# A change to a kernel

A Trainium2 kernel in raw Bass. Each change is traced through the code before it is run; then its result is given, and at the end why.

## The inputs

From the reference program:

~~~python
D_MODEL = 1024
BATCH = 1
SEQ = 1024
DEPTH = 1
N_ATTN_HEADS = 8
HEAD_DIM = 64
ATTN_WIDTH = N_ATTN_HEADS * HEAD_DIM
CONV_GROUPS = 8
CONV_WIDTH = 512
CONV_K = 3
D_FF = 4 * D_MODEL
PLE_DIM = 256
Q_BLOCK = 128
EPS = 1e-6
SPLIT_SIZES = (ATTN_WIDTH, ATTN_WIDTH, ATTN_WIDTH, CONV_WIDTH, CONV_WIDTH, CONV_WIDTH, D_MODEL, D_MODEL)
SPLIT_POINTS = tuple(int(v) for v in np.cumsum(SPLIT_SIZES)[:-1])
D_IN = sum(SPLIT_SIZES)
DEPTH_2 = 2
N_MEM = 256
BLOCK_Q = 128
MIX_WIDTH = D_MODEL
MEM_WIDTH = D_MODEL // 4
MAIN_WIDTH = MIX_WIDTH - MEM_WIDTH
MEM_HEADS = 4
MEM_DIM = MEM_WIDTH // MEM_HEADS
MLA_V = 64
MLA_HEADS = MAIN_WIDTH // MLA_V
MLA_NOPE = 64
MLA_ROPE = 32
MLA_QK = MLA_NOPE + MLA_ROPE
Q_LORA = 384
KV_LORA = 256
ROPE_THETA = 10000.0
MAX_POS_OFFSET = 4096
FOX_DIM = 64
FOX_HEADS = MAIN_WIDTH // FOX_DIM
N_A = (DEPTH_2 + 1) // 2
N_B = DEPTH_2 // 2
A_IN = Q_LORA + KV_LORA + MLA_ROPE + MEM_WIDTH + MIX_WIDTH
_drawn_inputs = setup_inputs
def setup_inputs(seed=0):
    out = dict(first_inputs(seed))
    for name, value in second_inputs(seed + 1).items():
        if name != "x":
            out[name + "_2"] = value
    return out
def setup_inputs(seed=0):
    import zlib
    import numpy as np
    out = dict(_drawn_inputs(seed))
    spreads = {}
    factors = {'g_ple': 8.0,
     'norm_pre_2': 5.145,
     'norm_post_2': 7.744,
     'mem_norm_2': 8.0,
     'q_norm_a_2': 8.0,
     'kv_norm_a_2': 8.0}
    for name, (base, spread) in spreads.items():
        noise = np.random.default_rng([zlib.crc32(name.encode()), seed]).standard_normal(out[name].shape)
        drawn = base * np.exp(spread * noise) if base else spread * noise
        out[name] = __import__('jax').numpy.asarray(drawn.astype(out[name].dtype))
    for name, factor in factors.items():
        out[name] = (out[name] * factor).astype(out[name].dtype)
    return out
~~~

## The kernel

This version passes the check below. Parts that the changes do not touch are left out, as marked.

~~~python
from contextlib import ExitStack
import numpy as np
import concourse.bass as bass
from concourse import mybir
F32 = mybir.dt.float32
F32R = mybir.dt.float32r
I32 = mybir.dt.int32
ALU = mybir.AluOpType
ACT = mybir.ActivationFunctionType
AX = mybir.AxisListType
P = 128
S = 1024
D = 1024
KT = D // P
HALF = 512
N_MEM = 256
# ... lines 17 to 19 left out
FF = 4 * D
FF_CHUNK = 256
# ... lines 22 to 29 left out
C_ID, C_ONE, C_TRI, C_REST = 0, 128, 256, 384
# ... lines 31 to 35 left out
V_PRE, V_POST, V_MLP, V_POSTMLP, V_PLE = 0, 8, 16, 24, 32
# ... lines 37 to 47 left out
class Tally:
    def __init__(self):
        self.counts = {}
    def now(self, what):
        return self.counts.get(what if isinstance(what, str) else id(what), 0)
    def take(self, what, k=1):
        before = self.now(what)
        self.counts[what if isinstance(what, str) else id(what)] = before + k
        return before
    def next(self, what, k=1):
        return self.take(what, k) + k
def program(nc, wall, vecs, consts, xt, pt, memt, pos, spill_x, spill_o, spill_out, spill_gate, out):
    ctx = ExitStack()
    def sb(name, shape, dt):
        return ctx.enter_context(nc.sbuf_tensor(name, shape, dt))
    def sem(name):
        return ctx.enter_context(nc.semaphore(name))
# ... lines 65 to 70 left out
    zero_r = sb("zero_r", [P, P], F32R)
# ... lines 72 to 75 left out
    with nc.sbuf_tensor("xold_t", [P, KT, S], F32) as xold_t, nc.sbuf_tensor("z_t", [P, KT, S], F32) as z_t:
# ... lines 77 to 84 left out
    rt, rs = (small[:, 0:8], small[:, 32:40]), small[:, 8:16]
    nm, rsum, rinv = (small[:, a:a + 4] for a in (20, 24, 28))
    region = nc.sbuf_base
    def at(unit, name, shape, dt, extra=0):
        with ExitStack() as s:
            if unit or extra:
                s.enter_context(nc.sbuf_tensor(name + "_below", [P, unit * UNIT // 4 + extra // 4], F32))
            t = s.enter_context(nc.sbuf_tensor(name, shape, dt))
        return t
    assert region + UNITS * UNIT <= nc.sbuf_usable_end, (region, nc.sbuf_usable_end)
    gate_t = z_t
    ident, ones = con[:, C_ID:C_ID + P], con[:, C_ONE:C_ONE + P]
# ... lines 97 to 103 stand in the diff
    vs = [(at(u, f"v_h{u}", [P, 8, P], F32R), at(u + 1, f"v_l{u}", [P, 8, P], F32R)) for u in (6, 16)]
    vts = [at(u, f"vt{u}", [P, S], F32) for u in (6, 16)]
    op = at(0, "op", [P, 2, S], F32R)
    op_h, op_l = op[:, 0, :], op[:, 1, :]
    zb = [at(18 + i, f"zb{i}", [P, 2, HALF], F32) for i in range(3)]
    pw_l = [at(18 + i, f"pw_l{i}", [P, 2, HALF], F32R) for i in range(3)]
    eb = [at(21 + i, f"eb{i}", [P, 2, HALF], F32) for i in range(3)]
    sp_l = [at(21 + i, f"sp_l{i}", [P, 2, HALF], F32R) for i in range(3)]
    sp_h = [at(24 + i, f"sp_h{i}", [P, 2, HALF], F32R) for i in range(2)]
    pw_h = at(26, "pw_h", [P, 2, HALF], F32R)
# ... lines 114 to 125 left out
    p_t = at(16, "p_t", [P, 2, S], F32)
    p_h, p_l = at(18, "p_h", [P, 2, S], F32R), at(20, "p_l", [P, 2, S], F32R)
    pg = at(22, "pg", [P, S], F32)
# ... lines 129 to 134 stand in the diff
    vm_l = [at(19 + 2 * i, f"vm_l{i}", [P, 2, 2 * P], F32R, 2048) for i in range(2)]
    prob = [[at(16, "prob00", [P, S], F32), at(17, "prob01", [P, S], F32)],
            [at(22, "prob10", [P, S], F32), at(23, "prob11", [P, S], F32)]]
    pt_h = [at(24 + i, f"pt_h{i}", [P, HALF], F32R) for i in range(2)]
    pt_l = [at(24 + i, f"pt_l{i}", [P, HALF], F32R, 2048) for i in range(2)]
    ot = at(26, "ot", [P, S], F32)
# ... lines 141 to 144 left out
    ka_h, ka_l = at(5, "ka_h", [P, S], F32R), at(6, "ka_l", [P, S], F32R)
    kvf = at(7, "kvf", [P, S], F32)
    va_h, va_l = at(15, "va_h", [P, 8, 64], F32R), at(15, "va_l", [P, 8, 64], F32R, 2048)
# ... lines 148 to 154 stand in the diff
    fvt = at(0, "fvt", [P, S], F32)
    a_base, a_head, b_all = at(1, "a_base", [P, S], F32), at(2, "a_head", [P, S], F32R), at(3, "b_all", [P, S], F32R)
    fx, fe, fone = at(4, "fx", [P, S], F32), at(5, "fe", [P, S], F32), at(6, "fone", [P, S], F32)
# ... lines 158 to 161 left out
    aux = ctx.enter_context(nc.psum_tensor("aux", [P, 2, HALF], F32))
    row = aux[:, :, :].rearrange("p a b -> p (a b)")
    ob = ctx.enter_context(nc.psum_tensor("ob", [P, 2, HALF], F32))
    init_in, p_in, m_in, pos_in, xold_in = map(sem, ("init_in", "p_in", "m_in", "pos_in", "xold_in"))
    x_in = [sem(f"x_in{k}") for k in range(KT)]
    raw_in, out_in = [sem(f"raw_in{i}") for i in range(2)], [sem(f"out_in{i}") for i in range(4)]
    ot_out, spill_done, end_out = map(sem, ("ot_out", "spill_done", "end_out"))
    w_high, w_split, slab_begun, work_done = map(sem, ("w_high", "w_split", "slab_begun", "work_done"))
    work_free = [sem(f"work_free{i}") for i in range(2)]
# ... lines 171 to 177 stand in the diff
    tri_done, d_ready, pwh_ready, pwl_ready = map(sem, ("tri_done", "d_ready", "pwh_ready", "pwl_ready"))
    av_done, oh_ready, o_ready = map(sem, ("av_done", "oh_ready", "o_ready"))
    abs_ready, ea_ready, pw_ready, rest_done = map(sem, ("abs_ready", "ea_ready", "pw_ready", "rest_done"))
    z_done, z_free, piece_done, piece_free = map(sem, ("z_done", "z_free", "piece_done", "piece_free"))
    op_left, o_in = map(sem, ("op_left", "o_in"))
    nm_ready, pn_ready, pt_done = map(sem, ("nm_ready", "pn_ready", "pt_done"))
    pth_ready, ptl_ready, oa_done, oa_taken = map(sem, ("pth_ready", "ptl_ready", "oa_done", "oa_taken"))
    table_ready, sin_ready, qn_ready, rope_ready = map(sem, ("table_ready", "sin_ready", "qn_ready", "rope_ready"))
    row_done = sem("row_done")
    ahead_ready, fox_ready = map(sem, ("ahead_ready", "fox_ready"))
    gate_out, gate_in = [sem(f"gate_out{i}") for i in range(2)], sem("gate_in")
    silu_ready = sem("silu_ready")
    block = ctx.enter_context(nc.Block())
    def barrier(eng, t, me):
        eng.drain().then_inc(me, 1)
        n = t.next("end")
        eng.wait_ge(act_end, n)
        eng.wait_ge(dve_end, n)
    SB_UNITS = []
    for pair in range(SB_PAIRS):
        for chunk in range(2):
            for kb in range(4 * chunk + 3, -1, -1):
                first = min(max(kb * P - chunk * HALF, 0), HALF - 256)
                SB_UNITS.append((pair, chunk, kb, first, HALF - first))
# ... lines 202 to 234 left out
    def _(sp):
        sp.dma_start(con[:], consts).then_inc(init_in, 16)
        sp.dma_start(vec[:], vecs).then_inc(init_in, 16)
        for k in range(KT):
            sp.dma_start(x_t[:, k, :], xt[k * P:(k + 1) * P, :]).then_inc(x_in[k], 16)
# ... lines 240 to 248 left out
        for k in range(KT):
            sp.wait_ge(final_ready, k + 1)
            sp.dma_start(out[k * P:(k + 1) * P, :], x_t[:, k, :]).then_inc(end_out, 16)
        sp.wait_ge(end_out, 16 * KT)
    @block.gpsimd
    def _(pool):
        def split(s, slab_words):
# ... lines 256 to 259 left out
            pool.tensor_tensor(wh[:, s, :, :], raw[:, s, :, :], ones.unsqueeze(1).broadcast_to([P, KT, P]), ALU.mult).then_inc(w_high, 1)
# ... lines 261 to 271 left out
    def _(pe):
# ... lines 273 to 285 left out
        def proj(w, sl, ks, rh, rl, n=S, ready=None):
            halves = [(a, min(a + HALF, n)) for a in range(0, n, HALF)]
# ... lines 288 to 298 left out
        def product(ks, rh, rl, n=S, ready=None, sl=None):
            sl = slab() if sl is None else sl
# ... lines 301 to 303 left out
        def transposes(src, n):
            w, slot = work()
            for j in range(n):
# ... lines 307 to 337 stand in the diff
        pe.wait_ge(init_in, 32)
        pe.wait_ge(const_ready, 1)
        norm_stats(KT, S)
        ready = norm_tiles(KT)
        def sb_project(piece, pair):
            if piece == "vt":
                evacuated(t.now("work") - 1)
# ... lines 345 to 347 left out
        def sb_part(step):
# ... lines 349 to 356 left out
            for k in range(a, b):
                if piece == "vt":
                    m = pe.transpose(ps[:, PIECE_SLOT, k * P:(k + 1) * P], vts[pair % 2][:, k * P:(k + 1) * P], ident)
# ... lines 360 to 369 left out
        def logits(u):
            pair, chunk, kb, first, n = SB_UNITS[u]
# ... lines 372 to 382 left out
        def suffix(u, tri):
            first, n = SB_UNITS[u][3:]
# ... lines 385 to 393 left out
        def av(u):
            pair, chunk, kb, first, n = SB_UNITS[u]
            pe.wait_ge(pwl_ready, u + 1)
            if first_of_chunk(u):
                if t.now("chunks") > 0:
                    pe.wait_ge(o_ready, t.now("chunks"))
# ... lines 400 to 443 left out
        t.take(tile_split, CONV_TILES)
        def from_split(ktiles):
            base = t.take(tile_split, ktiles)
            return lambda i: pe.wait_ge(tile_split, base + i + 1)
        ready = from_split(KT)
        with_sums(lambda m: product(range(KT), hh, hl, ready=ready if m == 0 else None))
        norm_row(S)
        split_ready = norm_tiles(KT)
        def ready(k):
            square_sums(k, KT, S)
            split_ready(k)
        nch = FF // FF_CHUNK
        for c in range(nch + 1):
            if c < nch:
# ... lines 458 to 460 left out
                if c == 0:
                    norm_row(S)
            if c > 0:
                b = t.take(tile_split, 2)
                for q in range(2):
                    sl = slab()
# ... lines 467 to 477 stand in the diff
        for q in range(2):
            sl = slab()
            for m in range(4):
                product([2 * m, 2 * m + 1], p_h, p_l, sl=sl, ready=ready)
                ready = None
# ... lines 483 to 493 stand in the diff
        for layer in range(2):
            for j in range(2):
                product(range(KT), m_h, m_l, n=N_MEM, ready=ready)
                ready = None
                if not row_made:
                    norm_row(S)
                    row_made = True
            for j in range(2):
                w = product(range(KT), m_h, m_l, n=N_MEM)
                evacuated(w)
                transposes(mv, 2)
        ready = norm_tiles(KT)
        def attend(heads, pieces, project, q_of, k_of, v_of, rows, keys_of, causal, bias=None):
            def scores(n, qi):
# ... lines 508 to 514 left out
                if bias:
                    if qi == 0:
                        pe.wait_ge(ahead_ready, t.next(ahead_ready))
                    parts.append((bias[0][:, q0:q0 + P], bias[1], P))
                for a, b in widths(keys):
# ... lines 520 to 523 left out
                    if masked:
                        m = pe.matmul(ps[:, slot, b - 256:b], id_r[:, :], neg_r[:, qi, :], start=False, stop=True,
                                      skip_group_check=True)
                m.then_inc(work_done, 1)
            def turn(n, j):
                if j == 0:
                    pe.wait_ge(pn_ready, t.next(pn_ready, 2))
# ... lines 531 to 556 left out
            for now, before, piece, following in attention_steps(heads, pieces):
# ... lines 558 to 562 left out
                for i in range(2):
                    if now is not None:
                        scores(now, i)
# ... lines 566 to 573 left out
        def memory_attention(layer, ready):
            product(range(KT), hh, hl, ready=ready)
            product(range(KT), hh, hl)
            attend(4, MEMORY[layer], lambda piece, group: product(range(KT), hh, hl),
                   lambda h: [q[:, h % 2, :] for q in pads[h // 2]], lambda h: (km_h[layer][:, h // 2, :], km_l[layer][:, h // 2, :]),
                   lambda h, kb: (vm_h[layer][:, kb, h * 64:h * 64 + 64], vm_l[layer][:, kb, h * 64:h * 64 + 64]),
                   P, lambda c: N_MEM, False)
# ... lines 581 to 583 left out
        def output():
            ready = from_split(KT)
            with_sums(lambda m: product(range(KT), y_h, y_l, ready=ready if m == 0 else None))
# ... lines 587 to 596 stand in the diff
        product(range(KT), hh, hl)
        norm_row(S)
        readykv = norm_tiles(2)
        product(range(KT), hh, hl)
        state = {}
        def latent_piece(piece, h):
# ... lines 603 to 605 left out
            elif piece == "kv":
# ... lines 607 to 612 left out
        evacuated(t.now("work") - 1)
# ... lines 614 to 616 left out
        norm_stats(KT, S)
        ready = norm_tiles(KT)
# ... lines 619 to 638 left out
    def _(act):
        t = Tally()
        def work():
            w = t.take("work")
            act.wait_ge(work_done, w + 1)
            return w, w % 2
        def skip(n=1):
            t.take("work", n)
        def evacuated(w):
            act.wait_ge(work_free[w % 2], w // 2 + 1)
        def chain(ins):
            ins.then_inc(act_chain, 1)
            act.wait_ge(act_chain, t.next(act_chain))
        def copy(out_, in_, scale=1.0):
            return act.activation(out_, in_, ACT.Copy, scale=scale)
        def take_out(dst, func=ACT.Copy, n=S, **kw):
            w, slot = work()
            act.activation(dst, ps[:, slot, 0:n], func, **kw).then_inc(work_free[slot], 1)
            return w
        def square(src, n=S):
            i = t.take(sq_used)
# ... lines 660 to 667 stand in the diff
                if ready:
                    ready(k)
                square(src[:, k, :], n)
            roots(n, d)
        def take_out_with_square(dst):
            w, slot = work()
            square(ps[:, slot, :])
            copy(dst, ps[:, slot, :]).then_inc(work_free[slot], 1)
        def norm_tiles(ktiles, n, dst, between=None):
            for k in range(ktiles):
                act.wait_ge(nt_ready, t.next(nt_ready))
                copy(dst[:, k, :], nt[k % 2][:, 0:n]).then_inc(nh_ready, 1)
                if between:
                    between(k)
        def updated():
            base = t.take(upd_ready, KT)
            return lambda i: act.wait_ge(upd_ready, base + i + 1)
# ... lines 685 to 689 left out
        norm_stats(x_t, KT, S, D, lambda k: act.wait_ge(x_in[k], 16))
# ... lines 691 to 706 left out
        for step in range(NU + 4):
# ... lines 708 to 738 left out
            if 0 <= done < NU and SB_UNITS[done][2] == 0:
# ... lines 740 to 745 left out
                copy(op_h[HI, cols], ob[0:64, 1, :]).then_inc(oh_ready, 1)
# ... lines 747 to 771 left out
        act.wait_ge(work_done, t.now("work"))
        act.wait_ge(tile_ready, base + KT)
        act.dma_start(x_t[:, :, :], xt.rearrange("(k p) s -> p k s", p=P)).then_inc(xold_in, 16)
# ... lines 775 to 780 left out
        for k in range(KT):
            updated_tile(k)
            square(x_t[:, k, :])
            act.activation(hh[:, k, :], x_t[:, k, :], ACT.Identity, scale=vcol(V_MLP + k)).then_inc(nh_ready, 1)
        roots(S, D)
        nch = FF // FF_CHUNK
        for c in range(nch + 1):
            if c < nch:
                for j in range(2):
                    w = t.take("work")
                    evacuated(w)
                    chain(act.activation(ff[:, :], fr[:, :], ACT.Square))
                    copy(f_h[c % 2][:, j, :], ff[:, :]).then_inc(high_ready, 1)
            if c == 1:
                for m in range(KT):
                    take_out(y_t[:, m, :])
            elif 1 < c < nch:
                skip(KT)
            elif c == nch:
                for m in range(KT):
                    w = t.take("work")
                    evacuated(w)
                    square(y_t[:, m, :])
        act.dma_start(p_t[:, :, :], pt.rearrange("(k p) s -> p k s", p=P)).then_inc(p_in, 16)
        roots(S, D)
        act.wait_ge(p_in, 16)
        for k in range(2):
            copy(p_h[:, k, :], p_t[:, k, :]).then_inc(high_ready, 1)
        norm_stats(x_t, KT, S, D, updated())
# ... lines 810 to 830 stand in the diff
        norm_tiles(KT, N_MEM, m_h)
        def memory_out(i):
            layer, j = i // 4, i % 2
            if i % 4 < 2:
                w, slot = work()
                copy(km_h[layer][:, j, :], ps[:, slot, 0:N_MEM]).then_inc(high_ready, 1)
            else:
                take_out(mv[:, :], n=N_MEM)
                w, slot = work()
                copy(vm_h[layer][:, :, j * P:(j + 1) * P], ps[:, slot, 0:N_MEM].rearrange("p (k f) -> p k f", k=2)).then_inc(high_ready, 1)
        norm_tiles(KT, S, hh, memory_out)
        def attend(heads, pieces, project, keys_of, tile_of):
            def turned():
                g = t.take("pt")
                act.wait_ge(pt_done, g + 1)
                copy(pt_h[g % 2][:, :], aux[:, g % 2, :]).then_inc(pth_ready, 1)
            for now, before, piece, following in attention_steps(heads, pieces):
                groups = keys_of(before % 4) // 256 if before is not None else 0
                for i in range(2):
                    if i < groups:
                        turned()
                    if now is not None:
                        keys = keys_of(now % 4)
                        w = t.take("work")
                        j = (2 * now + i) % 4
                        act.wait_ge(nm_ready, t.next(nm_ready))
# ... lines 857 to 862 left out
                if before is not None:
# ... lines 864 to 867 left out
                    if c == 0 and h % 2 == 0:
                        if t.now(ot_out) > 0:
                            act.wait_ge(ot_out, t.now(ot_out))
                    copy(ot[rows, c * 256:(c + 1) * 256], ob[0:64, o % 2, 0:256]).then_inc(oa_taken, 1)
                    if c == 3 and h % 2 == 1:
                        act.wait_ge(oa_taken, t.now("oa"))
                        act.dma_start(spill_out[tile_of(h // 2)], ot[:, :]).then_inc(ot_out, 16)
# ... lines 875 to 893 left out
        def gates_from_dram():
            for i in range(2):
                act.wait_ge(gate_out[i], 8 * t.now("gates"))
            act.dma_start(gate_t[:, :, :], spill_gate.rearrange("k p s -> p k s")).then_inc(gate_in, 16)
        def gates_and_output(gates_here):
            barrier(act, t, act_end)
            act.wait_ge(ot_out, t.now(ot_out))
# ... lines 901 to 905 left out
            def residual():
                act.wait_ge(spill_done, spilled[0])
                act.dma_start(xold_t[:, :, :], spill_x).then_inc(xold_in, 16)
# ... lines 909 to 949 left out
        act.activation(trig[HI, :], ang[1][HI, :], ACT.Sin).then_inc(sin_ready, 1)
# ... lines 951 to 962 left out
        def latent_piece(piece, h):
            if piece == "q":
                w, slot = work()
                copy(qf[LO, :], ps[LO, slot, :], SCALE_MLA).then_inc(qn_ready, 1)
                act.wait_ge(rope_ready, t.next(rope_ready))
# ... lines 968 to 979 left out
        ready = updated()
# ... lines 981 to 1010 left out
    def _(dve):
        t = Tally()
        def work():
            w = t.take("work")
            dve.wait_ge(work_done, w + 1)
            return w, w % 2
        def skip(n=1):
            t.take("work", n)
        def evacuated(w):
            dve.wait_ge(work_free[w % 2], w // 2 + 1)
        def link(ins):
            ins.then_inc(dve_chain, 1)
            return t.next(dve_chain)
        def chain(ins):
            dve.wait_ge(dve_chain, link(ins))
        def low(dst, src, hi):
            return dve.tensor_tensor(dst, src, hi.bitcast(F32), ALU.subtract)
        def low_out(dst, hi, slot_src, slot):
            dve.wait_ge(high_ready, t.next(high_ready))
# ... lines 1030 to 1040 stand in the diff
                if k < ktiles:
                    if k >= 2:
                        dve.wait_ge(norm_ready, base + k - 1)
                    dve.scalar_tensor_tensor(out=nt[k % 2][:, 0:n], in0=src[:, k, :], scalar=vcol(gain + k),
                                                 in1=row[:, 0:n], op0=ALU.mult, op1=ALU.mult).then_inc(nt_ready, 1)
                if k > 0:
                    dve.wait_ge(nh_ready, t.next(nh_ready))
                    low(lo[:, k - 1, :], nt[(k - 1) % 2][:, 0:n], hi[:, k - 1, :]).then_inc(norm_ready, 1)
                    if between:
                        between(k - 1)
# ... lines 1051 to 1057 stand in the diff
                if k < KT:
                    now = link(dve.scalar_tensor_tensor(out=ysrc[:, k, :], in0=ysrc[:, k, :], scalar=vcol(gain + k),
                                                        in1=row[:, :], op0=ALU.mult, op1=ALU.mult))
                if k > 0:
                    dve.wait_ge(dve_chain, before)
# ... lines 1063 to 1068 stand in the diff
                dve.memset(q[HI, 0, :].bitcast(F32), 0.0)
                i = dve.memset(q[LO, 1, :].bitcast(F32), 0.0)
            return i
        def q_pair(q_high, q_low):
            w, slot = work()
            dve.wait_ge(high_ready, t.next(high_ready))
            for h, rows in ((0, LO), (1, HI)):
                i = dve.scalar_tensor_tensor(out=q_low[rows, h, :], in0=ps[rows, slot, :], scalar=SCALE_64,
                                             in1=q_high[rows, h, :].bitcast(F32), op0=ALU.mult, op1=ALU.subtract)
            i.then_inc(work_free[slot], 1)
        dve.wait_ge(init_in, 32)
        for dst, c in ((tri_r, C_TRI), (rest_r, C_REST), (id_r, C_ID)):
            dve.tensor_copy(dst[:, :], con[:, c:c + P])
# ... lines 1082 to 1087 stand in the diff
                return
            dve.wait_ge(high_ready, t.next(high_ready))
            if piece == "q":
                q_high, q_low = pads[pair % 2]
                for h, rows in ((0, LO), (1, HI)):
                    i = dve.scalar_tensor_tensor(out=q_low[rows, h, :], in0=ps[rows, slot, :], scalar=SCALE_64,
                                                 in1=q_high[rows, h, :].bitcast(F32), op0=ALU.mult, op1=ALU.subtract)
                i.then_inc(free, 1)
            elif piece == "k":
# ... lines 1097 to 1103 left out
        for step in range(NU + 4):
            a, m, b = step, step - 1, step - 2
            if 0 <= b < NU:
                pair, chunk, kb, first, n = SB_UNITS[b]
                z = zb[b % 3]
                dve.wait_ge(tri_done, b + 1)
                d = dve.tensor_tensor(z[:, :, 0:n], z[:, :, 0:n], aux[:, :, first:first + n], ALU.subtract)
# ... lines 1111 to 1116 left out
            if 0 <= m < NU:
                pair, chunk, kb, first, n = SB_UNITS[m]
# ... lines 1119 to 1145 left out
            if 0 <= done < NU and SB_UNITS[done][2] == 0:
                chunk = SB_UNITS[done][1]
                dve.wait_ge(oh_ready, t.next(oh_ready))
                cols = slice(chunk * HALF, (chunk + 1) * HALF)
                low(op_l[LO, cols], ob[0:64, 0, :], op_h[LO, cols])
                low(op_l[HI, cols], ob[0:64, 1, :], op_h[HI, cols]).then_inc(o_ready, 1)
# ... lines 1152 to 1156 left out
        for j in range(CONV_TILES):
# ... lines 1158 to 1160 left out
            dve.tensor_tensor(cu[:, 2:2 + S], ps[:, slot, :], cc[:, :], ALU.mult).then_inc(work_free[slot], 1)
# ... lines 1162 to 1164 left out
            chain(dve.tensor_scalar(cv[:, :], cu[:, 2:2 + S], vcol(V_CONV + 8 + j), None, ALU.mult))
            for tap in (1, 0):
                chain(dve.scalar_tensor_tensor(out=cv[:, :], in0=cu[:, tap:tap + S], scalar=vcol(V_CONV + 4 * tap + j),
                                               in1=cv[:, :], op0=ALU.mult, op1=ALU.add))
            w, slot = work()
            dve.tensor_tensor(cv[:, :], cv[:, :], ps[:, slot, :], ALU.mult).then_inc(work_free[slot], 1)
            dve.wait_ge(high_ready, t.next(high_ready))
            low(c_l[:, j, :], cv[:, :], c_h[:, j, :]).then_inc(tile_split, 1)
        for m in range(KT):
            wa, wc = t.take("work"), t.take("work")
            w, slot = work()
            evacuated(wa)
            dve.tensor_tensor(ga[:, :], ps[:, slot, :], ga[:, :], ALU.mult).then_inc(work_free[slot], 1)
            w2, slot = work()
            evacuated(wc)
            dve.tensor_tensor(gc[:, :], ps[:, slot, :], gc[:, :], ALU.mult).then_inc(work_free[slot], 1)
            evacuated(w)
            evacuated(w2)
            dve.tensor_tensor(mix_t[:, m, :], ga[:, :], gc[:, :], ALU.add).then_inc(tile_ready, 1)
        for k in range(KT):
# ... lines 1185 to 1196 stand in the diff
        chain(dve.tensor_copy(row_sb[:, :], row[:, :]))
        nch = FF // FF_CHUNK
        t.take(tile_split, CONV_TILES + KT)
        for c in range(nch + 1):
            if c < nch:
                for j in range(2):
                    w, slot = work()
                    dve.scalar_tensor_tensor(out=fr[:, :], in0=ps[:, slot, :], scalar=0.0, in1=row_sb[:, :],
                                             op0=ALU.max, op1=ALU.mult).then_inc(work_free[slot], 1)
                    dve.wait_ge(high_ready, t.next(high_ready))
                    low(f_l[c % 2][:, j, :], ff[:, :], f_h[c % 2][:, j, :]).then_inc(tile_split, 1)
                    t.take(tile_split)
# ... lines 1209 to 1228 stand in the diff
            layer, j = i // 4, i % 2
            if i % 4 < 2:
                w, slot = work()
                low_out(km_l[layer][:, j, :], km_h[layer][:, j, :], ps[:, slot, 0:N_MEM], slot)
            else:
                skip()
                w, slot = work()
                low_out(vm_l[layer][:, :, j * P:(j + 1) * P], vm_h[layer][:, :, j * P:(j + 1) * P],
                        ps[:, slot, 0:N_MEM].rearrange("p (k f) -> p k f", k=2), slot)
        norm_row(S, 1)
        norm_tiles(x_t, KT, S, V_PRE2, hh, hl, memory_out)
        def attend(heads, pieces, project, keys_of, forget=False):
            def maximum(n, qi):
                w, slot = work()
                i = (2 * n + qi) % 4
                dve.tensor_reduce(nm[:, i:i + 1], ps[:, slot, 0:keys_of(n % 4)], AX.X, ALU.max, negate=True).then_inc(nm_ready, 1)
                return w
            def normed(n, qi, w):
                i = (2 * n + qi) % 4
                evacuated(w)
                chain(dve.reciprocal(rinv[:, i:i + 1], rsum[:, i:i + 1]))
                p = prob[n % 2][qi][:, 0:keys_of(n % 4)]
                dve.tensor_scalar(p, p, rinv[:, i:i + 1], None, ALU.mult).then_inc(pn_ready, 1)
            def turned():
                g = t.take("pt")
                dve.wait_ge(pth_ready, t.next(pth_ready))
                low(pt_l[g % 2][:, :], aux[:, g % 2, :], pt_h[g % 2][:, :]).then_inc(ptl_ready, 1)
            def forget_terms(n):
                h, c = divmod(n, 4)
                dve.tensor_scalar(a_head[:, c * 256:(c + 1) * 256], a_base[:, c * 256:(c + 1) * 256], ccol(C_HEAD + h),
                                  None, ALU.mult).then_inc(ahead_ready, 1)
            if forget:
                forget_terms(0)
            for now, before, piece, following in attention_steps(heads, pieces):
# ... lines 1263 to 1271 left out
                for i in range(2):
                    if now is not None:
                        normed(now, i, ws[i])
# ... lines 1275 to 1280 left out
        def memory_attention(layer):
            q_pair(*pads[0])
            q_pair(*pads[1])
            attend(4, MEMORY[layer], lambda piece, group: skip(), lambda c: N_MEM)
        def gates_and_output(gain, ready, gates_here):
            barrier(dve, t, dve_end)
            n_out = t.take("out_use", KT) // 4
            for m in range(KT):
                if gates_here:
                    w = t.take("work")
# ... lines 1291 to 1295 left out
                dve.wait_ge(out_in[m % 4], 16 * (n_out + m // 4 + 1))
                dve.tensor_tensor(g, g, go[m % 4][:, :], ALU.mult).then_inc(tile_ready, 1)
# ... lines 1298 to 1305 stand in the diff
            return dve.tensor_tensor(dst[64:96, :], ps[64:96, slot, :], dst[64:96, :], ALU.add)
        barrier(dve, t, dve_end)
# ... lines 1308 to 1313 stand in the diff
        chain(dve.tensor_scalar(a1, a0, ccol(C_INV, HI), None, ALU.mult))
        chain(dve.tensor_scalar(a2, a1, 1.0 / (2 * np.pi), None, ALU.mult))
        chain(dve.tensor_scalar(a2, a2, ccol(C_OFF, HI), None, ALU.add))
        chain(dve.tensor_scalar(a2, a2, 12582912.0, None, ALU.add))
        chain(dve.tensor_scalar(a2, a2, -12582912.0, None, ALU.add))
# ... lines 1319 to 1322 left out
        for c in (c1, c2, c3):
            chain(dve.scalar_tensor_tensor(out=a1, in0=a2, scalar=-c, in1=a1, op0=ALU.mult, op1=ALU.add))
        chain(dve.tensor_scalar(a1, a1, ccol(C_SHIFT, HI), None, ALU.add))
# ... lines 1326 to 1329 left out
        dve.wait_ge(sin_ready, t.next(sin_ready))
        chain(dve.tensor_scalar(trig[96:P, :], trig[96:P, :], ccol(C_SIGN, slice(96, P)), None, ALU.mult))
# ... lines 1332 to 1336 left out
        dve.tensor_scalar(trig[HI, :], trig[HI, :], SCALE_MLA, None, ALU.mult)
        barrier(dve, t, dve_end)
        dve.wait_ge(high_ready, t.next(high_ready))
# ... lines 1340 to 1343 left out
        def latent_piece(piece, h):
            if piece == "q":
                w, slot = work()
                dve.wait_ge(qn_ready, t.next(qn_ready))
                dve.tensor_tensor(qf[HI, :], ps[HI, slot, :], trig[HI, :], ALU.mult).then_inc(rope_ready, 1)
                dve.wait_ge(high_ready, t.next(high_ready))
# ... lines 1350 to 1370 left out
        chain(dve.scalar_tensor_tensor(out=fe[:, :], in0=fx[:, :], scalar=0.0, in1=fe[:, :], op0=ALU.min, op1=ALU.subtract))
        chain(dve.tensor_tensor_scan(out=fx[:, :], data0=fone[:, :], data1=fe[:, :], initial=0.0, op0=ALU.mult, op1=ALU.add))
# ... lines 1373 to 1400 left out
    for at, a, b in cols:
# ... lines 1402 to 1446 left out
    for at, g in gains:
# ... lines 1448 to 1456 left out
    before = i[:, None] < i[None, :]
# ... lines 1458 to 1504 left out
~~~

## The check

Each version is built for the chip and then run in the instruction-level simulator with its race detector on. The run must end, and the outputs must be finite and agree with the reference within bounds. A version can fail by a data race, a semaphore race, a deadlock, NaN or inf, wrong values, a read of memory that it has not written, or a refusal by the build. The simulator fills memory that was never written with NaN and refuses most reads of bytes that still belong to an earlier tile.

## Change 1, to the kernel above

~~~diff
--- before.py
+++ after.py
@@ -97,7 +97,7 @@
     x_t = at(0, "x_t", [P, KT, S], F32)
     y_t = at(8, "y_t", [P, KT, S], F32)
     sq = [at(24 + i, f"sq{i}", [P, S], F32) for i in range(2)]
-    diag = at(26, "diag", [P, S], F32)
+    acc = at(26, "acc", [P, S], F32)
     nt = [at(22 + i, f"nt{i}", [P, S], F32) for i in range(2)]
     pads = [(at(8 + 4 * i, f"qp_h{i}", [P, 2, S], F32R), at(10 + 4 * i, f"qp_l{i}", [P, 2, S], F32R)) for i in range(2)]
     ks = [(at(2 + 2 * i, f"k_h{i}", [P, S], F32R), at(3 + 2 * i, f"k_l{i}", [P, S], F32R)) for i in range(2)]
@@ -129,6 +129,7 @@
     m_t = at(16, "m_t", [P, KT, N_MEM], F32)
     m_h, m_l = at(10, "m_h", [P, KT, N_MEM], F32R), at(12, "m_l", [P, KT, N_MEM], F32R)
     mv = at(14, "mv", [P, N_MEM], F32)
+    m_sq, m_acc = at(18, "m_sq", [P, KT, N_MEM], F32), at(20, "m_acc", [P, N_MEM], F32)
     km_h = [at(18 + 2 * i, f"km_h{i}", [P, 2, N_MEM], F32R) for i in range(2)]
     km_l = [at(18 + 2 * i, f"km_l{i}", [P, 2, N_MEM], F32R, 2048) for i in range(2)]
     vm_h = [at(19 + 2 * i, f"vm_h{i}", [P, 2, 2 * P], F32R) for i in range(2)]
@@ -148,7 +149,7 @@
     qa, ka, va = ((qa_h, qa_l), (qa2_h, qa2_l)), ((ka_h, ka_l), (ka2_h, ka2_l)), ((va_h, va_l), (va2_h, va2_l))
     trig = at(18, "trig", [P, S], F32)
     qf = at(19, "qf", [P, S], F32)
-    ang = [at(26, "ang0", [P, S], F32), at(19, "ang1", [P, S], F32), at(18, "ang2", [P, S], F32)]
+    ang = [at(22, "ang0", [P, S], F32), at(19, "ang1", [P, S], F32), at(18, "ang2", [P, S], F32)]
     posi = at(15, "posi", [P, S], I32)
     kf = [(at(4 + 2 * i, f"kf_h{i}", [P, S], F32R), at(5 + 2 * i, f"kf_l{i}", [P, S], F32R)) for i in range(2)]
     vf = [(at(18 + 2 * i, f"vf_h{i}", [P, 8, P], F32R), at(19 + 2 * i, f"vf_l{i}", [P, 8, P], F32R)) for i in range(2)]
@@ -171,7 +172,8 @@
     act_end, dve_end, act_chain, dve_chain = map(sem, ("act_end", "dve_end", "act_chain", "dve_chain"))
     const_ready = sem("const_ready")
     high_ready, tile_ready, tile_split = map(sem, ("high_ready", "tile_ready", "tile_split"))
-    sq_ready, sq_used, rt_ready, diag_ready = map(sem, ("sq_ready", "sq_used", "rt_ready", "diag_ready"))
+    sq_ready, sq_used, rt_ready, rs_ready = map(sem, ("sq_ready", "sq_used", "rt_ready", "rs_ready"))
+    msq_ready, macc_ready, mstat_done = map(sem, ("msq_ready", "macc_ready", "mstat_done"))
     nt_ready, nh_ready, norm_ready = map(sem, ("nt_ready", "nh_ready", "norm_ready"))
     upd_ready, final_ready = map(sem, ("upd_ready", "final_ready"))
     ln_ready, sp_ready, sph_ready, spl_ready = map(sem, ("ln_ready", "sp_ready", "sph_ready", "spl_ready"))
@@ -307,31 +309,40 @@
                 m = pe.transpose(ps[:, slot, j * P:(j + 1) * P], src[:, j * P:(j + 1) * P], ident)
             m.then_inc(work_done, 1)
             return w
+        def clear_sums(bank):
+            pe.matmul(ob[:, bank, 0:8], zero_r[:, :].bitcast(F32), ones[:, 0:8], start=True, stop=True, skip_group_check=True)
+        def column_sums(src, n, bank):
+            for j in range(n // P):
+                m = pe.matmul(ob[:, bank, j:j + 1], src[:, j * P:(j + 1) * P], ones[:, 0:1],
+                              start=False, stop=True, skip_group_check=True)
+            return m
         def square_sums(k, ktiles, n, bank=0):
             pe.wait_ge(sq_ready, t.next(sq_ready))
             if k == 0:
-                pe.matmul(ob[:, bank, 0:8], zero_r[:, :].bitcast(F32), ones[:, 0:8], start=True, stop=True, skip_group_check=True)
-            at_slot = t.take("sq") % 2
+                clear_sums(bank)
+            column_sums(sq[t.take("sq") % 2], n, bank).then_inc(sq_used, 1)
+        def tile_sums(ktiles, n, bank=0):
+            first = t.take("sq", ktiles)
+            t.take(sq_ready, ktiles)
+            clear_sums(bank)
+            if ktiles > 2:
+                pe.wait_ge(sq_used, first + ktiles - 1)
+                column_sums(acc, n, bank)
+            for i in range(first + max(ktiles - 1, 0) if ktiles > 2 else first, first + ktiles):
+                pe.wait_ge(sq_ready, i + 1)
+                column_sums(sq[i % 2], n, bank).then_inc(sq_used, 1)
+        def norm_row(n):
+            pe.wait_ge(rs_ready, t.next(rs_ready))
             for j in range(n // P):
-                m = pe.matmul(ob[:, bank, j:j + 1], sq[at_slot][:, j * P:(j + 1) * P], ones[:, 0:1],
-                              start=False, stop=True, skip_group_check=True)
-            m.then_inc(sq_used, 1)
-        def norm_row(n):
-            pe.wait_ge(diag_ready, t.next(diag_ready))
-            for a in range(0, n, HALF):
-                b = min(a + HALF, n)
-                m = pe.matmul(row[:, a:b], ones, diag[:, a:b], start=True, stop=True)
+                m = pe.transpose(row[:, j * P:(j + 1) * P], rs[:, j:j + 1].broadcast_to([P, P]), ident)
             m.then_inc(row_done, 1)
         def norm_stats(ktiles, n):
-            for k in range(ktiles):
-                square_sums(k, ktiles, n)
+            tile_sums(ktiles, n)
             norm_row(n)
         def with_sums(make):
             for m in range(KT):
                 make(m)
-                if m > 0:
-                    square_sums(m - 1, KT, S)
-            square_sums(KT - 1, KT, S)
+            tile_sums(KT, S)
         def norm_tiles(ktiles):
             base = t.take(norm_ready, ktiles)
             return lambda i: pe.wait_ge(norm_ready, base + i + 1)
@@ -467,11 +478,7 @@
                     for m in range(4):
                         product([2 * m, 2 * m + 1], f_h[(c - 1) % 2], f_l[(c - 1) % 2], sl=sl,
                                 ready=(lambda i: pe.wait_ge(tile_split, b + i + 1)) if q == m == 0 else None)
-                        if c == nch and 4 * q + m >= 2:
-                            square_sums(4 * q + m - 2, KT, S)
-        for m in range(KT - 2, KT):
-            square_sums(m, KT, S)
-        norm_row(S)
+        norm_stats(KT, S)
         norm_stats(KT, S)
         nready = norm_tiles(KT)
         ready = from_split(2)
@@ -483,11 +490,10 @@
         for m in range(KT):
             product(range(KT), hh, hl, ready=nready)
             nready = None
-            if m > 0:
-                square_sums(m - 1, KT, N_MEM, 0)
-                square_sums(m - 1, KT, S, 1)
-        square_sums(KT - 1, KT, N_MEM, 0)
-        square_sums(KT - 1, KT, S, 1)
+        pe.wait_ge(macc_ready, 1)
+        clear_sums(0)
+        column_sums(m_acc, N_MEM, 0).then_inc(mstat_done, 1)
+        tile_sums(KT, S, 1)
         norm_row(N_MEM)
         ready = norm_tiles(KT)
         row_made = False
@@ -587,10 +593,8 @@
             norm_row(S)
         memory_attention(0, ready)
         product(range(KT), hh, hl)
-        for k in range(3):
-            square_sums(k, 3, S, 0)
-        for k in range(2):
-            square_sums(k, 2, S, 1)
+        tile_sums(3, S, 0)
+        tile_sums(2, S, 1)
         product(range(KT), hh, hl)
         norm_row(S)
         readyq = norm_tiles(3)
@@ -660,8 +664,8 @@
             if i >= 2:
                 act.wait_ge(sq_used, i - 1)
             act.activation(sq[i % 2][:, 0:n], src, ACT.Square).then_inc(sq_ready, 1)
-        def roots(n, d, bank=0, after=0):
-            act.wait_ge(sq_used, t.now(sq_used) - after)
+        def roots(n, d, bank=0):
+            act.wait_ge(sq_used, t.now(sq_used))
             act.activation(rt[bank][:, 0:n // P], ob[:, bank, 0:n // P], ACT.Sqrt, bias=ccol(C_EPS), scale=1.0 / d).then_inc(rt_ready, 1)
         def norm_stats(src, ktiles, n, d, ready=None):
             for k in range(ktiles):
@@ -810,21 +814,21 @@
         norm_tiles(KT, S, hh, lambda k: take_out(y_t[:, k, :]))
         act.dma_start(m_t[:, :, :], memt.rearrange("(k p) s -> p k s", p=P)).then_inc(m_in, 16)
         act.wait_ge(m_in, 16)
+        act.activation(m_sq[:, :, :], m_t[:, :, :], ACT.Square).then_inc(msq_ready, 1)
         base = t.take(tile_ready, KT)
         for m in range(KT):
             if m > 0:
-                square(m_t[:, m - 1, :], N_MEM)
                 act.wait_ge(tile_ready, base + m)
                 square(x_t[:, m - 1, :])
             take_out(pg[:, :], ACT.Sigmoid)
         act.wait_ge(tile_ready, base + KT)
-        square(m_t[:, KT - 1, :], N_MEM)
         square(x_t[:, KT - 1, :])
         spilled = [0]
         def spill():
             act.dma_start(spill_x, x_t[:, :, :]).then_inc(spill_done, 16)
             spilled[0] += 16
         spill()
+        act.wait_ge(mstat_done, 1)
         roots(N_MEM, D)
         roots(S, D, 1)
         barrier(act, t, act_end)
@@ -1030,11 +1034,25 @@
             low(dst, slot_src, hi).then_inc(work_free[slot], 1)
         def norm_row(n, bank=0):
             dve.wait_ge(rt_ready, t.next(rt_ready))
-            chain(dve.reciprocal(rs[:, 0:n // P], rt[bank][:, 0:n // P]))
-            for j in range(n // P):
-                i = dve.tensor_scalar(diag[:, j * P:(j + 1) * P], ident, rs[:, j:j + 1], None, ALU.mult)
-            i.then_inc(diag_ready, 1)
+            dve.reciprocal(rs[:, 0:n // P], rt[bank][:, 0:n // P]).then_inc(rs_ready, 1)
             dve.wait_ge(row_done, t.next(row_done))
+        def square_adder(ktiles):
+            first = t.take("sq", ktiles)
+            def add(k):
+                if k == 1:
+                    if first > 0:
+                        dve.wait_ge(sq_used, first)
+                    dve.wait_ge(sq_ready, first + 2)
+                    dve.tensor_tensor(acc[:, :], sq[first % 2][:, :], sq[(first + 1) % 2][:, :], ALU.add).then_inc(sq_used, 2)
+                elif 1 < k < ktiles - 1:
+                    dve.wait_ge(sq_ready, first + k + 1)
+                    dve.wait_ge(sq_used, first + k)
+                    dve.tensor_tensor(acc[:, :], acc[:, :], sq[(first + k) % 2][:, :], ALU.add).then_inc(sq_used, 1)
+            return add
+        def add_squares(ktiles):
+            add = square_adder(ktiles)
+            for k in range(1, ktiles - 1):
+                add(k)
         def norm_tiles(src, ktiles, n, gain, hi, lo, between=None):
             base = t.take(norm_ready, ktiles)
             for k in range(ktiles + 1):
@@ -1051,7 +1069,7 @@
         def norm(src, ktiles, n, gain, hi, lo, bank=0):
             norm_row(n, bank)
             norm_tiles(src, ktiles, n, gain, hi, lo)
-        def update(ysrc, xsrc, dst, gain, ready=upd_ready, low_part=None):
+        def update(ysrc, xsrc, dst, gain, ready=upd_ready, low_part=None, squares=None):
             norm_row(S)
             before = None
             for k in range(KT + 1):
@@ -1063,6 +1081,8 @@
                     dve.tensor_tensor(dst[:, k - 1, :], xsrc[:, k - 1, :], ysrc[:, k - 1, :], ALU.add).then_inc(ready, 1)
                     if low_part and k > 1:
                         low_part(k - 2)
+                    if squares and k > 1:
+                        squares(k - 2)
                 before = now
         def zero_pads(pads):
             for q in pads:
@@ -1082,6 +1102,7 @@
         dve.tensor_copy(neg_flat, con[:, C_NEG:C_NEG + 512])
         dve.memset(zero_r[:, :].bitcast(F32), 0.0)
         zero_pads(pads[0] + pads[1]).then_inc(const_ready, 1)
+        add_squares(KT)
         norm(x_t, KT, S, V_PRE, hh, hl)
         def sb_take(piece, pair, slot, free):
             if piece == "v":
@@ -1185,12 +1206,14 @@
             dve.wait_ge(high_ready, t.next(high_ready))
             low(hl[:, k, :], mix_t[:, k, :], hh[:, k, :]).then_inc(tile_split, 1)
         skip(KT)
+        add_squares(KT)
         dve.wait_ge(xold_in, 16)
         def low_part(k):
             dve.wait_ge(nh_ready, t.next(nh_ready))
             dve.scalar_tensor_tensor(out=hl[:, k, :], in0=x_t[:, k, :], scalar=vcol(V_MLP + k),
                                      in1=hh[:, k, :].bitcast(F32), op0=ALU.mult, op1=ALU.subtract).then_inc(norm_ready, 1)
         t.take(norm_ready, KT)
+        t.take("sq", KT)
         update(y_t, x_t, x_t, V_POST, low_part=low_part)
         low_part(KT - 1)
         norm_row(S)
@@ -1209,20 +1232,30 @@
             if c == 1:
                 skip(KT)
             elif c > 1:
+                if c == nch:
+                    squares = square_adder(KT)
                 for m in range(KT):
                     w, slot = work()
                     dve.tensor_tensor(y_t[:, m, :], y_t[:, m, :], ps[:, slot, :], ALU.add).then_inc(work_free[slot], 1)
-        update(y_t, x_t, x_t, V_POSTMLP)
+                    if c == nch and m > 1:
+                        squares(m - 1)
+        squares = square_adder(KT)
+        update(y_t, x_t, x_t, V_POSTMLP, squares=squares)
         for k in range(2):
             dve.wait_ge(high_ready, t.next(high_ready))
             low(p_l[:, k, :], p_t[:, k, :], p_h[:, k, :]).then_inc(tile_split, 1)
         norm(x_t, KT, S, V_PLE, hh, hl)
         skip(KT)
+        dve.wait_ge(msq_ready, 1)
+        dve.tensor_reduce(m_acc[:, :], m_sq[:, :, :].rearrange("p k s -> p s k"), AX.X, ALU.add).then_inc(macc_ready, 1)
+        squares = square_adder(KT)
         for m in range(KT):
             w = t.take("work")
             evacuated(w)
             chain(dve.tensor_tensor(pg[:, :], pg[:, :], y_t[:, m, :], ALU.mult))
             dve.tensor_tensor(x_t[:, m, :], x_t[:, m, :], pg[:, :], ALU.add).then_inc(tile_ready, 1)
+            if m > 1:
+                squares(m - 1)
         barrier(dve, t, dve_end)
         norm(m_t, KT, N_MEM, V_MEM, m_h, m_l)
         def memory_out(i):
@@ -1298,8 +1331,10 @@
                 dve.wait_ge(high_ready, t.next(high_ready))
                 low(y_l[:, m, :], g, y_h[:, m, :]).then_inc(tile_split, 1)
             skip(KT)
+            add_squares(KT)
             dve.wait_ge(xold_in, 32 if gain == V_POST2 else 48)
-            update(z_t, xold_t, x_t, gain, ready)
+            squares = square_adder(KT) if ready is upd_ready else None
+            update(z_t, xold_t, x_t, gain, ready, squares=squares)
         def rope(slot, dst):
             chain(dve.tensor_tensor(dst[64:96, :], ps[64:96, slot, :], trig[64:96, :], ALU.mult))
             chain(dve.tensor_tensor(ps[64:96, slot, :], ps[96:P, slot, :], trig[96:P, :], ALU.mult))
@@ -1308,6 +1343,9 @@
         zero_pads(pads[0] + pads[1])
         memory_attention(0)
         barrier(dve, t, dve_end)
+        dve.wait_ge(ot_out, 32)
+        add_squares(3)
+        t.take("sq", 2)
         dve.wait_ge(pos_in, 16)
         a0, a1, a2 = (a[HI, :] for a in ang)
         chain(dve.tensor_copy(a0, posi[HI, :]))
~~~

### Trace

**Step 1, the hunks.**
- Unit 26 holds `acc` in place of `diag`.
- New `m_sq` (units 18-19) and `m_acc` (unit 20).
- `ang0` moves from unit 26 to 22.
- Semaphores: `diag_ready` becomes `rs_ready`; `msq_ready`, `macc_ready`, `mstat_done` are new.
- PE: `clear_sums`, `column_sums` and `tile_sums` work on `ob` banks 0 and 1; `norm_row` transposes a broadcast `rs` column into `row` (`aux`).
- PE call sites: MLP tail, memory norm, latent norms.
- ACT: `roots` loses `after`; one square over all of `m_t`; a wait on `mstat_done`.
- DVE: `square_adder` and `add_squares` write `acc` and increment `sq_used`, and `update` gains `squares`.

**Step 2, the sq_used count in one group of eight.** Take first=0. ACT square 0 and 1 need nothing. DVE k=1 waits `sq_ready` 2, writes `acc`, adds 2. ACT square 2 waits `sq_used` 1, so the step to 2 meets it. DVE k=2 waits `sq_ready` 3 and `sq_used` 2, adds 1, giving 3. The last DVE trip, k=6, gives 7. PE waits `first + ktiles - 1` = 7, reads `acc`, then waits `sq_ready` 8, reads sq[1] and raises the count to 8.

ACT square 7 waits 6, which k=5 supplies. The next group's DVE start waits `sq_used, first` = 8, so PE has finished with `acc`. Two engines increment this semaphore, but can their increments interchange? PE's follows the wait on 7, and DVE's next follows the wait on 8; every step is ordered. The read of `acc` in k=2 is held by `dve.wait_ge(sq_used, first + k)`, which covers the missing same-engine guarantee that the Trainium skill's VectorE page warns of (a DRAIN does not make read-after-write safe).

**Step 3, groups of three and two.** With three, DVE runs only k=1 (+2); PE waits first+2, sums `acc`, then tile first+2. With two, the start index is `first`, PE sums both slots and never reads `acc`; DVE does `t.take("sq", 2)`. The counts agree.

**Step 4, an increment of 2.** `.then_inc(sq_used, 2)` on a VectorE instruction: the Trainium skill's overview says compute semaphores go by 1. No other printed compute increment exceeds 1, so the printed lines do not settle whether the builder objects. This stays a small risk.

**Step 5, bookkeeping across norms.** DVE takes: first norm 0-7, mix output 8-15, `t.take("sq", KT)` 16-23, MLP 24-31, PLE input 32-39, gating 40-47. PE takes: `norm_stats` 0-7, `with_sums` 8-15, eight `square_sums` 16-23, two `norm_stats` 24-39, `tile_sums(KT, S, 1)` 40-47. ACT no longer squares `m_t` through `sq`, so it agrees. Then 3 and 2 on each side. For the output, `add_squares(KT)` and a further adder only when `ready is upd_ready`, matching the later PE `norm_stats(KT, S)`.

**Step 6, can a DVE adder stall its own supplier?** MLP tail: at m=2 DVE has added y tile 2, then `squares(1)` waits for squares of tiles 0 and 1, which ACT makes after `evacuated(w)` for those tiles. At m=7 `squares(6)` needs tile 6, already evacuated.

`update`: k=3 calls `squares(1)` after `upd_ready` for tiles 0-2; k=8 calls `squares(6)`.

Gating: ACT squares x tile m-1 before `take_out(pg)` of trip m; DVE trip m has passed `evacuated(w)` for that take-out, so at m=2 tiles 0 and 1 are squared. Square 7 waits first+6, given by `squares(5)`. No cycle here.

**Step 7, norm_row by transpose.** The input is `rs[:, j:j+1].broadcast_to([P, P])`, so in[p,m]=rs[p,j] and out[m,p]=rs[p,j]: each partition gets the row, as `ones` times `diag` gave. Operand is fp32 in SBUF, output fp32 in PSUM. Four 128-column transposes share a bank, and nothing accumulates. The next reciprocal into `rs` follows `row_done`; PE reads `rs` after `rs_ready`.

**Step 8, clear_sums without a prior sq_ready wait.** The old clear followed `sq_ready`; the new one is first. Does ACT still read `ob`? After a norm, PE has passed `rs_ready`, which follows `rt_ready` and hence ACT's read. For `with_sums`, the products waited on `tile_split`, after the o/barrier work.

The latent norm is tighter. After memory attention, o=14 sits in bank 0 and o=15 in bank 1. ACT copies o=14 at the end of its step, then in the last step runs `turned()` and raises `pth_ready`. The consuming PE lines are left out, but a product of `pt_h` has to follow that signal; by ACT's strict FIFO the bank 0 copy is then over. Bank 1 is cleared only after PE has waited on DVE's adds, which follow `barrier(dve, t, dve_end)` and so ACT's drain. Bank 0 written while bank 1 is read is no collision, since the PSUM page sets collisions per bank and quadrant.

**Step 9, m_sq and m_acc.** `m_sq` is 8192 bytes, units 18-19, where `p_h` lay. ACT writes it after eight `take_out(y_t[:, k, :])`, each waiting `work_done`, so PE has finished reading `p_h` and `p_l`. `m_acc` is written after `msq_ready`. The reduce view [P,256,8] over X gives [P,256], legal for VectorE. PE waits `macc_ready` 1; ACT waits `mstat_done` 1 before `roots(N_MEM, D)`, and only later writes `km_h` over units 18 and 20. All three are used once, so constant 1 is right.

**Step 10, acc against ot, and ang0 at 22.** `ot` shares unit 26; four heads give two stores, 32 counts, and `dve.wait_ge(ot_out, 32)` precedes the first `acc` write. `ang0` overlays nt[0] and prob10; PE's reads of prob precede `pt_done`, which ACT awaited before the barrier. A later nt write is DVE's own, after the chained read of a0 where printed. Other tenants of unit 26 in the left-out allocations cannot be checked.

**Step 11, where ACT squares the latents.** DVE adds only after its barrier. If ACT squared the third latent tile before its own barrier, square first+2 would never be released. Those ACT lines are left out, but `sq` shares units 24-25 with `pt_h`/`pt_l`, which makes squaring after the barrier natural. Likewise, a left-out call using `after=` would refuse to build; the printed calls use none.

**Step 12, forecast.** No printed line yields a fault. The riskiest new access is `acc`, shared by DVE and PE and overlaid on `ot`, closed by the `sq_used` waits and `dve.wait_ge(ot_out, 32)`. Remaining doubts are the latent ACT order, which would hang, and the increment of 2. The version is expected to pass.

Verdict before the run: it passes the check (chance of passing: 75 in 100).

### Result

The version passed the check. It also gave the right result on a Trainium2 chip.

## Why change 1 passed

A near version failed with a data race:

~~~text
RaceCondition: Single-core race (core 0)
WRITE(acc) without proper synchronization with prior op READ(ot) that updates ot_out to 32, but this WRITE only waited on ot_out >= 16. The prior op is SDMA packets on HWDGE queue of Activation (qActDynamicHW) engines 0,1,2,3,4,5,6,7,8,9,10,11,12,13,14,15 (#16 on engine 0).
Prior Instruction I-19005 : ACT DMACopy wait:S[oa_taken]>=16 out=[dt.float32@spill_out_set+917504:[[1024, 128], [1, 1024]]] in=[dt.float32@ot_set:[[1024, 128], [1, 1024]]] queue=qActDynamicHW mode=Copy oob_is_err=True cce_op=AluOpType.bypass single_packet=False ant_dge_precooked=True  update:S[ot_out]+=16
[cut]
~~~

From that version to this one:

~~~diff
--- before.py
+++ after.py
@@ -1344,4 +1344,5 @@
         memory_attention(0)
         barrier(dve, t, dve_end)
+        dve.wait_ge(ot_out, 32)
         add_squares(3)
         t.take("sq", 2)
~~~

The riskiest overlap is unit 26, where the change puts `acc`. `ot`, which memory attention sends to DRAM, is at that same unit.

In `memory_attention(0)`, ACT starts a store of `ot` when `c == 3 and h % 2 == 1`. Four heads give two stores, and `ot_out` reaches 32. After `barrier(dve, t, dve_end)`, `add_squares(3)` makes DVE's first write to `acc` since those stores began. The barrier collects drains of ACT and DVE, not the completion of a store that ACT has only issued. The line that orders them is `dve.wait_ge(ot_out, 32)`.

The near version lacks only that line. Its message names WRITE(acc) against READ(ot) by I-19005, the store that "updates ot_out to 32", and says the write had waited only for 16. Likely that 16 came through ACT, which waits on the first store before refilling `ot`.

The deciding rule is on the DMA page: only the full completion increment shows that a DMA is done. The message applies it.

Within a group, `acc` passes between DVE and PE through `sq_used`: DVE raises it to first + 7 for eight tiles, PE waits for that, and the next group's first add waits for PE's increment to first + 8.

The trace in hindsight. The forecast was right. Step 10 decided it: two stores, 32 counts, and `dve.wait_ge(ot_out, 32)` before the first `acc` write that follows them. Step 2 closed the other risk, the sharing of `acc` between DVE and PE. The result settles three open doubts for this version: `.then_inc(sq_used, 2)` is accepted and ran on the chip (step 4), the unseen latent squares do not hang, and no left-out call still passes `after=` (step 11). Steps 8, 10 and 11 rested partly on left-out lines.

To carry over. When a compute engine's new buffer is placed over one that a DMA on an HWDGE queue still reads, count that DMA's stores and check that the first write waits for the last store's full completion count; a barrier of engine drains does not cover it.
